# A change to a kernel

A Trainium2 kernel in Tile. Each change is traced through the code before it is run; then its result is given, and at the end why.

## The inputs

From the reference program:

~~~python
D_MODEL = 1024
BATCH = 1
SEQ = 256
DEPTH = 2
GRID_W = 64
CTX_LEN = 256
HEAD_DIM = 64
N_BRANCH = 4
BRANCH_W = 256
MLA_HEADS = 4
MLA_NOPE = 64
MLA_ROPE = 32
MLA_V = 64
MLA_Q_RANK = 256
MLA_KV_RANK = 256
ML_HEADS = 4
ML_HEAD_DIM = 64
ML_CHUNK = 128
WG_HEADS = 4
WG_KV_HEADS = 2
WINDOW = 128
Q_BLOCK = 128
FN_GROUPS = 4
FN_GROUP_W = 64
D_FF = 2816
ROPE_BASE = 10000.0
EPS = 1e-6
IN_SPLITS = (MLA_Q_RANK, MLA_KV_RANK, MLA_ROPE,
             ML_HEADS * ML_HEAD_DIM, ML_HEADS * ML_HEAD_DIM, ML_HEADS * ML_HEAD_DIM, ML_HEADS * ML_HEAD_DIM, 4 * ML_HEADS,
             WG_HEADS * HEAD_DIM, WG_KV_HEADS * HEAD_DIM, WG_KV_HEADS * HEAD_DIM,
             FN_GROUPS * FN_GROUP_W)
D_IN = sum(IN_SPLITS)
kernel_name = "hybrid_dit_mla_mlstm_swa_fnet"
_drawn_inputs = setup_inputs
def setup_inputs(seed: int = 0) -> dict:
    key = jax.random.key(seed)
    ks = jax.random.split(key, 32)
    f32 = jnp.float32
    L, D = DEPTH, D_MODEL
    def nrm(k, shape, scale=1.0):
        return jax.random.normal(k, shape, f32) * scale
    def gain(k, shape):
        return 1.0 + nrm(k, shape, 0.05)
    f_bias = jnp.linspace(3.0, 6.0, ML_HEADS, dtype=f32)
    b_ml_gates = jnp.concatenate([
        nrm(ks[14], (L, ML_HEADS), 0.1),
        f_bias + nrm(ks[15], (L, ML_HEADS), 0.1),
        nrm(ks[16], (L, ML_HEADS), 0.1),
        f_bias + nrm(ks[17], (L, ML_HEADS), 0.1)], axis=-1)
    return {
        "x": nrm(ks[0], (BATCH, SEQ, D)),
        "c": nrm(ks[1], (BATCH, D)),
        "ctx": nrm(ks[2], (BATCH, CTX_LEN, D)),
        "c_ctx": nrm(ks[3], (D,)),
        "w_mod": nrm(ks[4], (L, D, 6 * D), 0.5 * D ** -0.5),
        "b_mod": nrm(ks[5], (L, 6 * D), 0.02),
        "g_pre_mix": gain(ks[6], (L, D)),
        "g_post_mix": gain(ks[7], (L, D)),
        "g_pre_ffn": gain(ks[8], (L, D)),
        "g_post_ffn": gain(ks[9], (L, D)),
        "w_in": nrm(ks[10], (L, D, D_IN), D ** -0.5),
        "g_qa": gain(ks[11], (L, MLA_Q_RANK)),
        "w_uq": nrm(ks[12], (L, MLA_Q_RANK, MLA_HEADS * (MLA_NOPE + MLA_ROPE)), MLA_Q_RANK ** -0.5),
        "g_kva": gain(ks[13], (L, MLA_KV_RANK)),
        "w_ukv": nrm(ks[18], (L, MLA_KV_RANK, MLA_HEADS * (MLA_NOPE + MLA_V)), MLA_KV_RANK ** -0.5),
        "w_ml_conv": nrm(ks[19], (L, 3, 2 * ML_HEADS * ML_HEAD_DIM), 3 ** -0.5),
        "b_ml_gates": b_ml_gates,
        "wg_sink": nrm(ks[20], (L, WG_HEADS), 0.5),
        "w_gate": nrm(ks[21], (L, N_BRANCH, D, D), D ** -0.5),
        "b_gate": nrm(ks[22], (L, N_BRANCH, D), 0.02),
        "w_branch": nrm(ks[23], (L, N_BRANCH, BRANCH_W, D), BRANCH_W ** -0.5),
        "w_out": nrm(ks[24], (L, D, D), D ** -0.5),
        "w_up": nrm(ks[25], (L, D, 2 * D_FF), D ** -0.5),
        "w_ffn_conv": nrm(ks[26], (L, 3, D_FF), 3 ** -0.5),
        "b_ffn_conv": nrm(ks[27], (L, D_FF), 0.02),
        "w_down": nrm(ks[28], (L, D_FF, D), D_FF ** -0.5),
    }
def setup_inputs(seed=0):
    import zlib
    import numpy as np
    out = dict(_drawn_inputs(seed))
    spreads = {}
    factors = {'g_post_ffn': 2.732,
     'g_qa': 8.0,
     'g_kva': 8.0,
     'wg_sink': 8.0,
     'b_gate': 8.0,
     'b_ffn_conv': 7.67}
    for name, (base, spread) in spreads.items():
        noise = np.random.default_rng([zlib.crc32(name.encode()), seed]).standard_normal(out[name].shape)
        drawn = base * np.exp(spread * noise) if base else spread * noise
        out[name] = jnp.asarray(drawn.astype(out[name].dtype))
    for name, factor in factors.items():
        out[name] = (out[name] * factor).astype(out[name].dtype)
    return out
~~~

## The kernel

This version passes the check below. Parts that the changes do not touch are left out, as marked.

~~~python
from contextlib import ExitStack, nullcontext
from itertools import chain
import numpy as np
import concourse.bass as bass
import concourse.tile as tile
from concourse import mybir
from concourse._compat import with_exitstack
F32 = mybir.dt.float32
F32R = mybir.dt.float32r
BF16 = mybir.dt.bfloat16
I32 = mybir.dt.int32
AF = mybir.ActivationFunctionType
ALU = mybir.AluOpType
AX = mybir.AxisListType
D = 1024
KT = D // 128
SEQ = 256
CTX = 256
T = CTX + SEQ
NT = T // 128
L = 2
D_FF = 2816
NF = D_FF // 128
GRID_W = 64
# ... lines 25 to 28 left out
V_BMOD, V_GPRE, V_GPOST, V_GPREF, V_GPOSTF = 0, 48, 56, 64, 72
# ... lines 30 to 33 left out
C_TU, C_TL, C_K = 2048, 2176, 2304
C_MASK, C_N = 2304, 2816
# ... lines 36 to 41 stand in the diff
def constants():
    c = np.zeros((128, C_N), np.float64)
# ... lines 44 to 56 left out
    row, col = (n // GRID_W).astype(np.float32), (n % GRID_W).astype(np.float32)
# ... lines 58 to 65 left out
    wc, ws = tables(16)
# ... lines 67 to 84 left out
def pack(x, c, ctx, c_ctx, w_mod, b_mod, g_pre_mix, g_post_mix, g_pre_ffn, g_post_ffn,
         w_in, g_qa, w_uq, g_kva, w_ukv, w_ml_conv, b_ml_gates, wg_sink,
         w_gate, b_gate, w_branch, w_out, w_up, w_ffn_conv, b_ffn_conv, w_down):
    A = {}
# ... lines 89 to 103 left out
    seg = [w_in[:, :, o[i]:o[i + 1]] for i in range(12)]
# ... lines 105 to 111 left out
        A[n] = t.reshape(L, KT, 128, -1).transpose(0, 2, 1, 3).reshape(L, 128, -1)
# ... lines 113 to 124 left out
    A["wout"] = tiles_fm(w_out)
    up = tiles_fm(w_up).reshape(L, 2, NF, 128, 1024)
    A["wup"] = up.transpose(0, 2, 1, 3, 4)
    A["wdn"] = tiles_fm(w_down)
    return {k: np.ascontiguousarray(v) for k, v in A.items()}
class Net:
    def __init__(self, ctx, tc, A, dbg=None):
        self.tc, self.nc, self.A, self.dbg = tc, tc.nc, A, dbg
        pool = lambda n, **k: ctx.enter_context(tc.tile_pool(name=n, **k))
        self.cp = pool("cp", bufs=1)
# ... lines 135 to 140 left out
        self.ps = pool("ps", bufs=4, space=bass.MemoryType.PSUM)
# ... lines 142 to 145 left out
    def u(self, shape, dt=F32):
        return self.up.tile([128] + list(shape), dt, tag="u", name=self.nm("u"))
    def t2(self, shape, dt=F32, tag="t2", bufs=None):
        tag = {"kwg": "kr", "P": "pp", "PT": "pp", "ytm": "pp", "dg": "pp", "yt": "pp", "cv": "pp"}.get(tag, tag)
        bufs = {"t2": 8, "rs": 2, "kr": 2, "pp": 5, "tg": 2}[tag]
        return self.tp.tile([128] + list(shape), dt, tag=tag, name=self.nm(tag), bufs=bufs)
# ... lines 152 to 155 left out
    def pa(self, shape):
        return self.ps.tile([128] + list(shape), F32, tag="a", name=self.nm("pa"), bufs=5)
# ... lines 158 to 179 stand in the diff
        for i, (ah, al, bh, bl) in enumerate(pairs):
            mm(out, ah, bh, start=i == 0, stop=False)
            mm(out, ah, bl, start=False, stop=False)
            mm(out, al, bh, start=False, stop=i == n - 1)
            yield 3 * bh.shape[-1]
    def mm3(self, out, pairs):
        for _ in self.mm3_steps(out, pairs):
            pass
    def gemm_steps(self, out, w, x, cols, k0=0, m=128, ms=128, off=0):
        wh, wl = w
        pairs = []
        for k, (xh, xl) in enumerate(x):
            s = slice(off + (k0 + k) * ms, off + (k0 + k) * ms + m)
            pairs.append((wh[:, s], wl[:, s], xh[:, cols], xl[:, cols]))
        return self.mm3_steps(out, pairs)
    def gemm(self, *args, **kw):
        for _ in self.gemm_steps(*args, **kw):
            pass
    def fill(self, us):
        self.owed = min(self.owed, 0) + us * 2400
        while self.owed > 0 and self.fillers:
            try:
                self.owed -= next(self.fillers[0])
            except StopIteration:
                self.fillers.pop(0)
    def finish(self, f):
        while f in self.fillers:
            self.fill(1)
        self.owed = 0
    def gemm_tm(self, outs, x, ws, n, kg):
        steps = []
        for tt, out in outs:
            cols = slice(tt * 128, tt * 128 + 128)
# ... lines 213 to 218 left out
    def split(self, hi, lo, src, scale=None):
        nc = self.nc
        if scale is None:
            nc.scalar.copy(hi, src)
            nc.vector.tensor_tensor(lo, src, hi.bitcast(F32), op=ALU.subtract)
        else:
            nc.scalar.activation(hi, src, AF.Copy, scale=scale)
            nc.vector.scalar_tensor_tensor(lo, src, scale, hi.bitcast(F32), op0=ALU.mult, op1=ALU.subtract)
# ... lines 227 to 256 left out
        ps = self.pa([T])
# ... lines 258 to 260 left out
    def sums(self, out, parts, n):
        prev = None
        for j in range(n):
            for i, p in enumerate(parts):
                ins = self.nc.tensor.matmul(out[:, j:j + 1], p[:, j * 128:j * 128 + 128], self.one[:, 0:1], start=i == 0, stop=i == len(parts) - 1)
# ... lines 266 to 279 left out
    def rstd(self, tiles, cols, room):
        n = (cols.stop - cols.start) // 128
        part = self.squares(tiles, cols)
        room(0)
        ps = self.pa([NT])
        self.sums(ps, part, n)
        room(1)
        v = self.sm([16], "nv", bufs=1)[:, :n]
        self.nc.vector.tensor_scalar(v, ps[:, :n], 1.0 / (128 * len(tiles)), EPS, op0=ALU.mult, op1=ALU.add)
        return self.spread(self.rsqrt(v))
    def new_pair(self):
        return tuple(self.hp.tile([128, T], F32R, tag="h", name=self.nm(n)) for n in ("hh", "hl"))
# ... lines 292 to 297 stand in the diff
        t = self.t2([T])
        nc.vector.tensor_tensor(t[:, oc], self.xcols(m, oc), r[:, oc], op=ALU.mult)
        for cs, b in segs:
            a, s = Am[:, m, b:b + 1], Bm[:, m, b:b + 1]
            nc.scalar.activation(hi[:, cs], t[:, cs], AF.Identity, scale=a, bias=s)
            if vector:
# ... lines 304 to 309 stand in the diff
        oc = self.span(segs)
        yg = self.acc[:, m, oc]
        new = [self.t2([T]) for _ in range(3 if more else 1)]
        sq, xy, yy = [t[:, oc] for t in new] if more else (new[0][:, oc], None, None)
        nc.scalar.activation(sq, src[:, oc], AF.Square)
        for cs, b in segs:
# ... lines 316 to 322 stand in the diff
            for p, q in zip(self.run3, new):
                nc.vector.tensor_tensor(p[:, oc], p[:, oc], q[:, oc], op=ALU.add)
        else:
# ... lines 326 to 332 stand in the diff
            self.nc.tensor.matmul(o[:, :p.shape[-1]], self.one[:, :o.shape[0]], p, start=first, stop=not first)
    def post_runs(self, segs):
        self.s0, self.s12 = self.pa([T]), self.pa([T])
        self.post_sums(enumerate([t[:, self.span(segs)] for t in self.run3]), True)
# ... lines 337 to 344 left out
    def post_end(self, segs, more):
        nc = self.nc
        oc = self.span(segs)
        final = oc.stop == T
        w = oc.stop - oc.start
        J = w // 32
        small = lambda t: self.sm([16], t, bufs=1)[:, :J]
        v, p, q, r4 = small("nv"), small("np"), small("nq"), small("nr")
# ... lines 353 to 364 stand in the diff
            if not more:
                return
            s = self.fold(self.s12[0:64], w)
            nc.vector.tensor_tensor(p[32:64], s[32:64], r[32:64], op=ALU.mult)
            nc.vector.scalar_tensor_tensor(q[0:32], s[0:32], 2.0, p[32:64], op0=ALU.mult, op1=ALU.add)
            nc.vector.tensor_tensor(q[0:32], q[0:32], r[0:32], op=ALU.mult)
            nc.vector.scalar_tensor_tensor(v2, q[0:32], 1.0 / D, v2, op0=ALU.mult, op1=ALU.add)
            r2 = self.rsqrt(v2)
            for i in range(4):
                nc.vector.tensor_copy(r4[32 * i:32 * i + 32], r2)
            self.unfold(r4, self.rx[:, oc])
    def closing(self, ws, product, segs, G, more):
        self.rb, self.rx = (self.t2([T], tag="rs") for _ in range(2))
        for i, seg in enumerate(segs):
            cs = seg[0]
# ... lines 380 to 397 stand in the diff
        return self.x[m][:, oc.start - self.xc0:oc.stop - self.xc0]
    def streams(self, c0):
        return [(slice(s, s + 256), 1 if s == 0 else 0) for s in (0, 256) if s >= c0]
    def load_x(self, c0, queue=None):
        nc = self.nc
        self.x, self.xt, self.xc0 = [], [], c0
        n = 2 * T // (T - c0)
        for m in range(0, KT, n):
            t = self.u([n, T - c0])
# ... lines 407 to 416 stand in the diff
        self.vec = [self.cp.tile([128, V_N], F32, tag=f"vec{l}", name=f"vec{l}") for l in range(L)]
        cin = self.cp.tile([128, 16], F32, tag="cin", name="cin")
        self.xms = self.cp.tile([128, T // 32], F32, tag="xms", name="xms")
        self.cs = self.cp.tile([128, KT, 32], F32, tag="cs", name="cs")
        nc.sync.dma_start(out=cin, in_=A["c"])
        nc.sync.dma_start(out=self.vec[0], in_=A["vecs"][0])
        nc.sync.dma_start(out=self.k[:, :256], in_=A["consts"][:, :256])
        self.xd = A["x"]
# ... lines 425 to 430 stand in the diff
        nc, A = self.nc, self.A
        nc.sync.dma_start(out=self.k[:, 256:], in_=A["consts"][:, 256:C_K])
        wm = self.t2([T])
        nc.sync.dma_start(out=wm, in_=A["consts"][:, C_MASK:C_MASK + 512])
        for l in range(1, L):
# ... lines 436 to 440 left out
        self.idb = self.cp.tile([128, 128], BF16, tag="idb", name="idb")
        self.masks = self.cp.tile([128, 4, 128], BF16, tag="masks", name="masks")
        nc.vector.tensor_copy(self.idb, self.ident)
# ... lines 444 to 450 stand in the diff
        mods = self.mods[l]
        todo = [(r, k) for r in rounds for k in range(KT)]
        loaded = []
        def load():
            if todo:
                r, k = todo.pop(0)
                st = self.u([4, 256])
                queue.dma_start(out=st, in_=self.A["wmod"][l, r, k].rearrange("p (g n) -> p g n", g=4))
                loaded.append((r, k, st))
        def steps():
            b = self.vec[l][:, V_BMOD:V_BMOD + 48].unsqueeze(2).to_broadcast([128, 48, 2])
            while loaded or todo:
# ... lines 463 to 472 stand in the diff
                    src = tr.rearrange("p (t c) -> p t c", c=32)[:, :, 0:2]
                    if r < 2:
                        src = src.rearrange("p (s m) t -> p s m t", s=2)
                        for s in range(2):
                            o = slice(8 * s + 4 * r, 8 * s + 4 * r + 4)
                            nc.vector.tensor_tensor(mods[:, o], src[:, s], b[:, o], op=ALU.add)
                    else:
                        o = slice(8 * r, 8 * r + 8)
                        nc.vector.tensor_tensor(mods[:, o], src, b[:, o], op=ALU.add)
# ... lines 482 to 487 stand in the diff
            o = self.cp.tile([128, KT, 2], F32, tag=f"{name}{l}", name=f"{name}{l}")
        n = ms[1] - ms[0]
        g = self.vec[l][:, vcol + ms[0]:vcol + ms[1]].unsqueeze(2).to_broadcast([128, n, 2])
        src = self.mods[l][:, seg * 8 + ms[0]:seg * 8 + ms[1]]
        dst = o[:, ms[0]:ms[1]]
        if plus_one:
            nc.vector.scalar_tensor_tensor(dst, src, 1.0, g, op0=ALU.add, op1=ALU.mult)
        else:
            nc.vector.tensor_tensor(dst, src, g, op=ALU.mult)
        return o
    def shift(self, l, seg):
        return self.mods[l][:, seg * 8:seg * 8 + 8]
# ... lines 500 to 508 left out
        nc.vector.tensor_tensor(dst, src, cos, op=ALU.mult)
        nc.vector.tensor_tensor(dst, dst, t, op=ALU.add)
    def win(self, l, t, h, cols):
        w = self.weights(self.A["win"][l, t], 1024)
        ps = self.pg([T])
        self.gemm(ps[:, cols], w, h, cols)
        return ps
    def win_steps(self, l, t, h, cols):
        w = self.weights(self.A["win"][l, t], 1024)
# ... lines 518 to 526 stand in the diff
        self.tm_steps = chain.from_iterable(self.gemm_tm(tiles[i:i + abreast], h, self.wtm, NA, KA) for i in range(0, NT, abreast))
    def token_major(self, l, h, c0):
        nc = self.nc
        self.vml = self.u([NT, 4, 65])
        self.vwg = self.cp.tile([128, NT, 2, 65], F32, tag="vwg", name=self.nm("vwg"))
# ... lines 532 to 537 left out
        for _ in self.tm_steps:
            pass
        for tt, ps in enumerate(self.tm):
# ... lines 541 to 552 left out
    def fnet(self, l, c0):
# ... lines 554 to 557 left out
        for si, (cs, _) in enumerate(self.streams(c0)):
# ... lines 559 to 567 left out
        for f in range(2):
            pa, pb = self.pa([2, 129]), self.pa([2, 127])
# ... lines 570 to 580 left out
    def chain(self, ins, prev):
        if prev is not None:
            self.tc.add_manual_dep(ins.ins if hasattr(ins, "ins") else ins, prev, mybir.DependencyInfo(
                mybir.DependencyClass.NoSync, mybir.DependencyReason.DATA), reason="one accumulation at a time in a bank")
    def pv(self, O, j, lhs, rhs, prev):
        n = len(lhs)
        for i in range(n):
            ins = self.nc.tensor.matmul(O[:, j], lhs[i], rhs[i], start=i == 0, stop=i == n - 1)
# ... lines 589 to 591 left out
    def to_fm(self, ytm, tt, y, mul=None):
        nc = self.nc
        yh, yl = y
        cs = slice(tt * 128, tt * 128 + 128)
        ps = self.pa([2, 128])
# ... lines 597 to 603 left out
    def attend(self, tts, score, v_of, scale, y, room, sinks=None, masks=None):
# ... lines 605 to 661 left out
        for it in items + [None] * 3:
# ... lines 663 to 672 left out
            self.fill(room[1])
            a = new
    def normed(self, l, src, cols, g, r):
        hi, lo = self.newy()
        for i in range(2):
# ... lines 678 to 683 stand in the diff
        oc = slice(c0, T)
        vec = self.vec[l]
        cq, ckv = self.u([2, T]), self.u([2, T])
# ... lines 687 to 690 left out
        self.fillers.append(qk)
        def queries(i):
            ps = self.win(l, i, h, oc)
            nc.scalar.copy(cq[:, i, oc], ps[:, oc])
# ... lines 695 to 701 stand in the diff
        for tt in range(NT):
            nc.tensor.transpose(pkr[:, tt * 128:tt * 128 + 128], self.krt[:, tt].rearrange("p a b -> p (a b)"), self.ident)
        kr = self.t2([T], tag="kr")[0:96]
        nc.scalar.copy(kr[:, :CTX], pkr[:, :CTX])
# ... lines 706 to 728 left out
        for hd in range(4):
            ps = self.pa([T])
# ... lines 731 to 733 left out
            rows = slice(64, 96) if hd % 2 == 0 else slice(0, 32)
# ... lines 735 to 740 stand in the diff
        self.attend(range(c0 // 128, NT), lambda i, q, k: [(Q[i // 2][rs[i % 2], i % 2, q], K[i // 2][rs[i % 2], i % 2, k])],
                    lambda j, i: V[:, j, i], MLA_SCALE, y, room)
# ... lines 743 to 746 left out
        allc, oc = slice(0, T), slice(c0, T)
# ... lines 748 to 757 left out
        ps = yield from self.win_steps(l, 12, h, allc)
# ... lines 759 to 764 left out
    def window(self, l, h, c0):
# ... lines 766 to 772 left out
        room = (1.5, 1.1) if c0 == 0 else (1.2, 1.0)
# ... lines 774 to 778 left out
    def conv3(self, dst, ps, segs, w, bias=None):
        nc = self.nc
        kw = {} if bias is None else {"bias": bias}
        cs = slice(segs[0].start, segs[-1].stop)
# ... lines 783 to 788 left out
    def mlstm_gates(self, l):
# ... lines 790 to 794 left out
        nc.scalar.activation(e, a, AF.Exp, scale=-1.0)
# ... lines 796 to 815 left out
        for i, (o, lt, r) in enumerate(steps):
            ins = mm(o, lt, r, start=i == 0, stop=i == len(steps) - 1)
# ... lines 818 to 854 left out
        nc.scalar.activation(E, m, AF.Exp, scale=-1.0)
# ... lines 856 to 884 left out
        oc = slice(c0, T)
# ... lines 886 to 890 left out
    def mlstm(self, l, h, c0):
        nc = self.nc
        allc, oc = slice(0, T), slice(c0, T)
# ... lines 894 to 903 left out
        def decays(hd):
            if ctx_out:
                W = [[self.u([2, T])] for _ in range(2)]
# ... lines 907 to 909 left out
            else:
                W = [self.u([NT, T - c0]) for _ in range(2)]
            for d in range(2):
# ... lines 913 to 926 left out
                for j in range(NT):
                    for lo, up in full[d][j]:
                        lo = max(lo, q0)
# ... lines 930 to 932 left out
        def scores(hd, W):
            rows = slice(64 * (hd % 2), 64 * (hd % 2) + 64)
            for j in range(NT):
# ... lines 936 to 940 left out
                for d in range(2):
# ... lines 942 to 949 left out
                    for a, c in merged:
                        cs = slice(a * 128, c * 128)
# ... lines 952 to 954 left out
        def values(hd, W):
            parts = []
            for d in range(2):
                O = self.pa([NT, 65])
# ... lines 959 to 982 left out
        room = (4.0, 0.8, 2.0) if ctx_out else (2.0, 0.4, 1.5)
        self.fill(3)
        W = decays(0)
        for hd in range(4):
# ... lines 987 to 991 left out
            parts = values(hd, W)
            if hd < 3:
                W = decays(hd + 1) if ctx_out else W2
# ... lines 995 to 1003 left out
    def merge(self, l, s, h, y, c0, first):
        nc = self.nc
        oc = slice(c0, T)
        hb = self.hb
        yy = [(y[0][:, i], y[1][:, i]) for i in range(2)]
        for m in range(KT):
            w = self.weights(self.A["wgate"][l, s * KT + m], 1024)
            if m % 4 == 0:
                wb = self.weights(self.A["wbr"][l, s, m // 4], 1024)
            pg = self.pg([T])
            yield from self.gemm_steps(pg[:, oc], w, h, oc)
            tg = self.t2([T], tag="tg", bufs=2)
            nc.scalar.activation(tg[:, oc], pg[:, oc], AF.Tanh, scale=0.5, bias=hb[:, s * KT + m:s * KT + m + 1])
# ... lines 1017 to 1027 stand in the diff
        self.acc = self.cp.tile([128, KT, T], F32, tag="acc", name=self.nm("acc"))
        self.hb = self.sm([32], "hb")
# ... lines 1030 to 1034 left out
        self.fillers.append(self.merge(l, 1, h, ym, c0, False))
        yw = self.window(l, h, c0)
        self.fillers.append(self.merge(l, 2, h, yw, c0, False))
        self.finish(self.fillers[-1])
        if self.dbg:
# ... lines 1040 to 1067 stand in the diff
                    pass
                self.post_tile(ps, m, segs, G, True)
# ... lines 1070 to 1075 stand in the diff
        oc = slice(segs[0].start, segs[-1].stop)
        if j == 0:
            self.first = [[self.pf([T]) for _ in w] for w in self.ahead]
# ... lines 1079 to 1091 stand in the diff
        cv = self.t2([T], tag="cv")
        self.conv3(cv, pa, segs, [vec[:, V_FCONV + NF * i + j:V_FCONV + NF * i + j + 1] for i in range(3)],
                   bias=vec[:, V_FB + j:V_FB + j + 1])
# ... lines 1095 to 1100 stand in the diff
        segs = [cs for cs, _ in self.streams(c0)]
        self.acc = self.cp.tile([128, KT, T], F32, tag="acc", name=self.nm("acc"))
        j0 = 0
        for n in FG:
            g = []
# ... lines 1106 to 1114 stand in the diff
            x = [(t[:, 0], t[:, 1]) for t in g]
            def product(ps, m, w, cs):
                yield from self.gemm_steps(ps[:, cs], w, x, cs)
                y = self.acc[:, m, cs]
                if j0 == 0:
                    nc.scalar.copy(y, ps[:, cs])
                else:
                    nc.vector.tensor_tensor(y, y, ps[:, cs], op=ALU.add)
            product.direct = False
# ... lines 1124 to 1137 stand in the diff
    def between(self, n=1):
        for _ in range(n):
            while self.queue:
                try:
                    next(self.queue[0])
                    break
                except StopIteration:
                    self.queue.pop(0)
    def run(self):
        nc = self.nc
        self.start()
        self.queue, self.fillers, self.owed, self.held, self.mods = [], [], 0, 0, {}
        part = self.squares(self.x, slice(0, T))
        ps = self.pa([T])
# ... lines 1152 to 1154 left out
        rb = self.t2([T], tag="rs")
        self.unfold(self.rsqrt(self.xms), rb)
        h = self.new_h()
        A = None
        self.wtm = []
        mod, load = self.mod_rounds(0, (0, 1), nc.sync)
# ... lines 1161 to 1179 stand in the diff
            c0 = CTX if last else 0
# ... lines 1181 to 1193 stand in the diff
        segs = self.streams(c0)
# ... lines 1195 to 1242 stand in the diff
def tile_net(ctx: ExitStack, tc: tile.TileContext, A, dbg=None):
    with tc.manual_schedule(engines={mybir.EngineType.PE}):
# ... lines 1245 to 1250 left out
    A = {k: nc.dram_tensor(k, v.shape, mybir.dt.from_np(v.dtype), kind="ExternalInput").ap() for k, v in arrays.items()}
# ... lines 1252 to 1257 left out
~~~

## The check

Each version is built for the chip and then run in the instruction-level simulator with its race detector on. The run must end, and the outputs must be finite and agree with the reference within bounds. A version can fail by a data race, a semaphore race, a deadlock, NaN or inf, wrong values, a read of memory that it has not written, or a refusal by the build. The simulator fills memory that was never written with NaN and refuses most reads of bytes that still belong to an earlier tile. Tile gives a tile its slot at its first write; tiles of one tag take their slots in the order in which the code first writes them, while other ready work may be reordered; a deadlock over slots is found when the kernel is built. The race detector takes semaphore waits and drains, with what follows from them, as order. Queue order serves between TensorE's matmuls and transposes, except in the row-tile case below; on another engine it does not order a compute instruction's write after an earlier compute instruction's read, whatever the distance. It also counts as data races, when nothing orders them, two engines on one PSUM bank and 32-partition quadrant, reads included; two matmuls from different row tiles of one tiling mode into one bank and quadrant; and two Pool instructions in which different Q7 cores both read or both write the same 16 partitions, the cores being counted from each operand's start partition. A wait on an engine's compute instruction covers its earlier compute instructions. Most reads of SBUF or PSUM bytes last written under another tensor's name are refused, padding included.

## Change 1, to the kernel above

~~~diff
--- before.py
+++ after.py
@@ -36,6 +36,27 @@
 WMAX = 1024
 FG = (8, 7, 7)
 HOLD = (1, 3)
+HA, HB = 3, 0
+S0 = (0, 1, 2, 3)
+RES = 7
+DEEP = 1
+CF = 1.5
+PAUSE = (4, 0, 0, 4, 2, 2)
+PRIME = (0, 7)
+LOOK = 2
+FF = (0, 0.5, 0)
+WP = (3,)
+RK = 4
+SPLIT = (4, 4)
+SPQ = 0
+F = (0.4, 0.9, 1, 0.4)
+WTM0, WTM1 = {2: 2, 5: 3}, {1: 4}
+FWM = (0, 1, 3, 5)
+FWP = ()
+LO = 6
+FD = (2, 5)
+HOW = (0, 0)
+WPO = (1,)
 NA, NB = 432, 256
 KA, KB = 2, 4
 AHEAD = 2
@@ -158,22 +179,35 @@
     def pf(self, shape):
         self.turn = not getattr(self, "turn", False)
         return self.pa(shape) if self.turn else self.pg(shape)
-    def weights(self, src, cols, ahead=False):
-        nc = self.nc
+    def weights(self, src, cols, ahead=False, pool=False, dve=False):
+        return self.parts(self.staged(src, cols), cols, ahead, pool, dve)
+    def staged(self, src, cols):
         st = self.wp.tile([128, WMAX], F32, tag="st", name=self.nm("st"))
+        self.nc.sync.dma_start(out=st[:, :cols], in_=src)
+        return st
+    def parts(self, st, cols, ahead=False, pool=False, dve=False):
+        nc = self.nc
         if ahead:
             hi, lo = self.u([WMAX], F32R), self.u([WMAX], F32R)
         else:
             hi = self.wp.tile([128, WMAX], F32R, tag="wh", name=self.nm("wh"))
             lo = self.wp.tile([128, WMAX], F32R, tag="wl", name=self.nm("wl"))
-        nc.sync.dma_start(out=st[:, :cols], in_=src)
         held = self.held > 0
         self.held -= 1
         with self.tc.issue_after(self.act) if held else nullcontext():
             nc.scalar.copy(hi[:, :cols], st[:, :cols])
         with self.tc.issue_after(self.res) if held else nullcontext():
-            (nc.gpsimd if ahead or held else nc.vector).tensor_tensor(lo[:, :cols], st[:, :cols], hi.bitcast(F32)[:, :cols], op=ALU.subtract)
+            (nc.gpsimd if (ahead or held or pool) and not dve else nc.vector).tensor_tensor(lo[:, :cols], st[:, :cols], hi.bitcast(F32)[:, :cols], op=ALU.subtract)
         return hi, lo
+    def stream(self, srcs):
+        first = [self.staged(*s) for s in srcs[:LOOK + 1]]
+        yield
+        got = [self.parts(t, n) for t, (_, n) in zip(first, srcs)]
+        yield
+        for i in range(len(srcs)):
+            while len(got) < min(i + 1 + LOOK, len(srcs)):
+                got.append(self.weights(*srcs[len(got)]))
+            yield got[i]
     def mm3_steps(self, out, pairs, n=None):
         mm = self.nc.tensor.matmul
         n = n or len(pairs)
@@ -292,6 +326,9 @@
     def new_h(self):
         return [self.new_pair() for _ in range(KT)]
     def modulate(self, h, m, segs, r, Am, Bm, vector=False):
+        for _ in self.modulate_steps(h, m, segs, r, Am, Bm, vector):
+            pass
+    def modulate_steps(self, h, m, segs, r, Am, Bm, vector=False):
         nc = self.nc
         oc = self.span(segs)
         hi, lo = h[m]
@@ -304,6 +341,7 @@
                 nc.vector.tensor_scalar(t[:, cs], t[:, cs], a, s, op0=ALU.mult, op1=ALU.add)
             else:
                 nc.scalar.activation(t[:, cs], t[:, cs], AF.Identity, scale=a, bias=s)
+        yield
         nc.vector.tensor_tensor(lo[:, oc], t[:, oc], hi.bitcast(F32)[:, oc], op=ALU.subtract)
     def post_tile(self, src, m, segs, G, more):
         nc = self.nc
@@ -316,7 +354,7 @@
             act = nc.scalar.activation(self.acc[:, m, cs], src[:, cs], AF.Identity, scale=G[:, m, b:b + 1])
         if more:
             act = nc.scalar.activation(yy, yg, AF.Square)
-            (nc.gpsimd if m == KT - 1 else nc.vector).tensor_tensor(xy, self.xcols(m, oc), yg, op=ALU.mult)
+            (nc.gpsimd if m == KT - 1 and oc.start == self.xc0 else nc.vector).tensor_tensor(xy, self.xcols(m, oc), yg, op=ALU.mult)
         if m == 0:
             self.run3 = new
         elif m < KT - 1:
@@ -326,7 +364,7 @@
             self.last3 = [t[:, oc] for t in new]
             if oc.stop == T:
                 self.act = getattr(act, "ins", act)
-                self.held = 3
+                self.held = HA
     def post_sums(self, parts, first):
         for i, p in parts:
             o = self.s12[32 * i - 32:32 * i] if i else self.s0
@@ -353,12 +391,17 @@
         v2 = self.xms[0:32, oc.start // 32:oc.stop // 32]
         parts = list(enumerate(self.last3))
         if final:
-            self.fill(0.4)
+            self.fill(F[0])
+            if oc.start > self.xc0:
+                self.post_runs(segs)
+                self.fill(F[1])
         self.post_sums(parts[:1], False)
+        if final:
+            self.fill(F[3])
         self.post_sums(parts[1:], False)
         if final:
-            self.fill(3)
-        with self.tc.manual_schedule(engines={mybir.EngineType.DVE}):
+            self.fill(F[2])
+        with self.in_order():
             nc.vector.tensor_scalar(v, self.fold(self.s0, w), 1.0 / D, EPS, op0=ALU.mult, op1=ALU.add)
             r = self.rsqrt(v)
             self.unfold(r, self.rb[:, oc])
@@ -380,18 +423,32 @@
             for m, w in ws:
                 ps = self.pg([T])
                 for k, _ in enumerate(product(ps, m, w, cs)):
-                    if i and m == ws[0][0] and k == 5:
-                        self.post_end(segs[i - 1:i], more)
-                    if m == KT - 1 and k == 5:
+                    if i and m == ws[0][0]:
+                        if k == 0:
+                            self.post_runs(segs[i - 1:i])
+                        if k == 4:
+                            self.post_end(segs[i - 1:i], more)
+                        if k == 5:
+                            early = segs[i - 1:i]
+                    if len(segs) == 1 and m == KT - 1 and k == 5:
                         self.post_runs([seg])
                 self.post_tile(ps if product.direct else self.acc[:, m], m, [seg], G, more)
-    def residual(self, m, segs):
-        oc = self.span(segs)
-        t, x = self.t2([T]), self.xcols(m, oc)
-        self.nc.gpsimd.tensor_tensor(t[:, oc], self.acc[:, m, oc], self.rb[:, oc], op=ALU.mult)
-        ins = (self.nc.gpsimd if m == 0 else self.nc.vector).tensor_tensor(x, x, t[:, oc], op=ALU.add)
-        if m == 0:
+                if i and m == KT - 2:
+                    for j in range(KT):
+                        self.scale(j, early)
+        if len(segs) > 1:
+            for j in range(RK):
+                self.residual(j, early)
+    def scale(self, m, segs):
+        acc = self.acc[:, m, self.span(segs)]
+        ins = self.nc.gpsimd.tensor_tensor(acc, acc, self.rb[:, self.span(segs)], op=ALU.mult)
+        if m == RES:
             self.res = getattr(ins, "ins", ins)
+    def residual(self, m, segs, dve=False):
+        x = self.xcols(m, self.span(segs))
+        (self.nc.gpsimd if m == 0 and not dve else self.nc.vector).tensor_tensor(x, x, self.acc[:, m, self.span(segs)], op=ALU.add)
+    def in_order(self):
+        return self.tc.manual_schedule(engines={mybir.EngineType.DVE})
     def span(self, segs):
         return slice(segs[0][0].start, segs[-1][0].stop)
     def xcols(self, m, oc):
@@ -407,10 +464,10 @@
             (queue or nc.gpsimd).dma_start(out=t, in_=self.xd[:, m:m + n, c0:])
             self.xt.append(t)
             self.x += [t[:, i] for i in range(n)]
-    def spill(self, m, c0, c1):
+    def spill(self, m, c0, c1, queue=None):
         n = 2 * T // (T - c0)
         if m % n == n - 1:
-            self.nc.gpsimd.dma_start(out=self.xd[:, m - n + 1:m + 1, c1:], in_=self.xt[m // n][:, :, c1 - c0:])
+            (queue or self.nc.gpsimd).dma_start(out=self.xd[:, m - n + 1:m + 1, c1:], in_=self.xt[m // n][:, :, c1 - c0:])
     def start(self):
         nc, A = self.nc, self.A
         self.k = self.cp.tile([128, C_K], F32, tag="k", name="k")
@@ -425,6 +482,10 @@
         self.load_x(0, nc.sync)
         nc.vector.memset(self.cs, 0.0)
         nc.scalar.activation(self.cs[:, :, 0:2], cin.rearrange("p (k t) -> p k t", t=2), AF.Silu)
+        self.col = self.cp.tile([128, 2, 32], F32, tag="col", name="col")
+        nc.vector.memset(self.col, 0.0)
+        for i in range(2):
+            nc.vector.memset(self.col[:, i, i:i + 1], 1.0)
         self.one = self.k[:, C_ONE:C_ONE + 128]
         self.ident = self.k[:, C_ID:C_ID + 128]
     def start2(self):
@@ -444,7 +505,7 @@
         nc.vector.tensor_copy(self.masks, wm.rearrange("p (a b) -> p a b", a=4))
     def kc(self, o, n, p=slice(0, 128)):
         return self.k[p, o:o + n]
-    def mod_rounds(self, l, rounds, queue):
+    def mod_rounds(self, l, rounds, queue, pool=()):
         nc = self.nc
         if rounds[0] == 0:
             self.mods[l] = self.cp.tile([128, 48, 2], F32, tag=f"mod{l}", name=f"mod{l}")
@@ -463,10 +524,21 @@
                 if not loaded:
                     load()
                 r, k, st = loaded.pop(0)
-                if k == 0:
-                    ps = self.pa([256])
-                for g in range(4):
-                    nc.tensor.matmul(ps[32 * g:32 * g + 32], self.cs[:, k], st[:, g], start=k == 0, stop=k == KT - 1)
+                if r in pool:
+                    if k == 0:
+                        sums = [self.u([4, 256]) for _ in range(2 if l < L - 1 or r < 2 else 1)]
+                    for i, t in enumerate(sums):
+                        self.accumulate(t, st, self.cs[:, k, i:i + 1], k == 0, l)
+                    if k == KT - 1:
+                        ps = self.pa([256])
+                        for i, t in enumerate(sums):
+                            for g in range(4):
+                                nc.tensor.matmul(ps[32 * g:32 * g + 32], self.col[:, i], t[:, g], start=i == 0, stop=i == len(sums) - 1)
+                else:
+                    if k == 0:
+                        ps = self.pa([256])
+                    for g in range(4):
+                        nc.tensor.matmul(ps[32 * g:32 * g + 32], self.cs[:, k], st[:, g], start=k == 0, stop=k == KT - 1)
                 if k == KT - 1:
                     tr = self.t2([256], tag="kr")
                     nc.vector.transpose(tr, ps)
@@ -482,6 +554,22 @@
                 load()
                 yield 1200
         return steps(), load
+    def accumulate(self, o, w, c, first, l):
+        nc = self.nc
+        o, w = (t.rearrange("p g n -> p (g n)") for t in (o, w))
+        if first:
+            nc.vector.tensor_scalar(o, w, c, None, op0=ALU.mult)
+        elif HOW[l] == 0:
+            nc.vector.scalar_tensor_tensor(o, w, c, o, op0=ALU.mult, op1=ALU.add)
+        else:
+            for i in range(2):
+                p = self.t2([512])
+                s = slice(512 * i, 512 * i + 512)
+                if HOW[l] == 1:
+                    nc.gpsimd.tensor_scalar(p, w[:, s], c, None, op0=ALU.mult)
+                else:
+                    nc.scalar.activation(p, w[:, s], AF.Copy, scale=c)
+                nc.gpsimd.tensor_tensor(o[:, s], o[:, s], p, op=ALU.add)
     def gain(self, l, seg, vcol, plus_one, name, ms=(0, KT), o=None):
         nc = self.nc
         if o is None:
@@ -518,9 +606,9 @@
         ps = self.pg([T])
         yield from self.gemm_steps(ps[:, cols], w, h, cols)
         return ps
-    def tm_weights(self, l, i, ahead=False):
+    def tm_weights(self, l, i, ahead=False, pool=False):
         name, n, kg, i = ("wta", NA, KA, i) if i < 4 else ("wtb", NB, KB, i - 4)
-        return self.weights(self.A[name][l][:, kg * i * n:kg * (i + 1) * n], kg * n, ahead)
+        return self.weights(self.A[name][l][:, kg * i * n:kg * (i + 1) * n], kg * n, ahead, pool)
     def tm_start(self, h, abreast):
         self.tm = [self.pf([T]) for _ in range(NT)]
         tiles = [(tt, ps[:, :NA]) for tt, ps in enumerate(self.tm)]
@@ -678,6 +766,9 @@
             self.nc.vector.scalar_tensor_tensor(src[:, i, cols], src[:, i, cols], self.vec[l][:, g + i:g + i + 1], r, op0=ALU.mult, op1=ALU.mult)
             self.split(hi[:, i, cols], lo[:, i, cols], src[:, i, cols])
         return [(hi[:, i], lo[:, i]) for i in range(2)]
+    def pause(self, i, c0):
+        self.fill(1.5 + i)
+        self.between(PAUSE[2 * (c0 > 0) + i])
     def mla(self, l, h, c0):
         nc = self.nc
         allc = slice(0, T)
@@ -695,7 +786,7 @@
         rkv = self.rstd([ckv[:, 0], ckv[:, 1]], allc, queries)
         wkv = self.weights(self.A["wukv"][l], 1024)
         kvn = self.normed(l, ckv, allc, V_GKVA, rkv)
-        rq = self.rstd([cq[:, 0], cq[:, 1]], oc, lambda i: self.fill(1.5 + i))
+        rq = self.rstd([cq[:, 0], cq[:, 1]], oc, lambda i: self.pause(i, c0))
         fourier = self.fnet(l, c0)
         next(fourier)
         pkr = self.pa([T])[0:96]
@@ -735,6 +826,7 @@
             self.rows = rows
             self.rope(q[rows, CTX:], ps[rows, CTX:], self.kc(C_MCOS, 256, rows), self.kc(C_MSIN, 256, rows), perm)
         self.fill(2)
+        self.between(PAUSE[4 + (c0 > 0)])
         rs = [slice(0, 96), slice(0, 128)]
         y = self.newy()
         room = (1.5, 1.5) if c0 == 0 else (1.2, 1.2)
@@ -1017,11 +1109,17 @@
             self.between()
             pp = self.pg([T])
             yield from self.gemm_steps(pp[:, oc], wb, yy, oc, ms=512, off=128 * (m % 4))
-            if first:
-                nc.vector.scalar_tensor_tensor(self.acc[:, m, oc], tg[:, oc], 1.0, pp[:, oc], op0=ALU.add, op1=ALU.mult)
-            else:
-                nc.vector.scalar_tensor_tensor(tg[:, oc], tg[:, oc], 1.0, pp[:, oc], op0=ALU.add, op1=ALU.mult)
-                nc.vector.tensor_tensor(self.acc[:, m, oc], self.acc[:, m, oc], tg[:, oc], op=ALU.add)
+            final = s == 2 and c0 > 0
+            with self.in_order() if final and m == KT - 1 else nullcontext():
+                if first:
+                    nc.vector.scalar_tensor_tensor(self.acc[:, m, oc], tg[:, oc], 1.0, pp[:, oc], op0=ALU.add, op1=ALU.mult)
+                else:
+                    nc.vector.scalar_tensor_tensor(tg[:, oc], tg[:, oc], 1.0, pp[:, oc], op0=ALU.add, op1=ALU.mult)
+                    nc.vector.tensor_tensor(self.acc[:, m, oc], self.acc[:, m, oc], tg[:, oc], op=ALU.add)
+                if final:
+                    self.halve(h, m, c0)
+            if final and m in FWM:
+                self.first_weights(l, FWM.index(m))
     def mixer(self, l, h, c0):
         nc = self.nc
         oc = slice(c0, T)
@@ -1040,28 +1138,32 @@
             for n, y in (("yf", yf), ("ya", ya), ("ym", ym), ("yw", yw)):
                 for i, p in enumerate("hl"):
                     self.dbg(f"{n}{p}{l}", y[i].bitcast(F32)[:, :, oc])
-        al = []
+        if c0 > 0:
+            return h
+        al = [self.new_pair() for _ in range(KT)]
         for m in range(KT):
-            a = self.new_pair()
-            self.split(a[0][:, oc], a[1][:, oc], self.acc[:, m, oc], scale=0.5)
-            al.append(a)
+            self.halve(al, m, c0)
         return al
+    def halve(self, al, m, c0):
+        n = slice(0, T - c0)
+        self.split(al[m][0][:, n], al[m][1][:, n], self.acc[:, m, c0:], scale=0.5)
     def project(self, l, al, c0, G, load):
         segs = self.streams(c0)
         oc = slice(c0, T)
-        room = 4 if c0 == 0 else 6
-        self.ahead = [[None, None] for _ in range(AHEAD)]
+        room = 4 if c0 == 0 else LO
         ws = []
         def product(ps, m, w, cs):
-            return self.gemm_steps(ps[:, cs], w, al, cs)
+            return self.gemm_steps(ps[:, cs], w, al, slice(cs.start - c0, cs.stop - c0))
         product.direct = True
         for m in range(KT):
-            w = self.weights(self.A["wout"][l, m], 1024)
+            w = self.weights(self.A["wout"][l, m], 1024, pool=c0 > 0 and m in WPO)
             if m >= KT - room:
                 load()
             i = KT - 2 - 2 * AHEAD
-            if i <= m < KT - 2:
-                self.ahead[(m - i) // 2][(m - i) % 2] = self.weights(self.A["wup"][l, (m - i) // 2, (m - i) % 2], 1024, True)
+            if c0 == 0 and i <= m < KT - 2:
+                self.first_weights(l, m - i)
+            if c0 > 0 and m in FWP:
+                self.first_weights(l, len(FWM) + FWP.index(m))
             if m < KT - HOLD[len(segs) - 1]:
                 ps = self.pf([T])
                 for _ in product(ps, m, w, oc):
@@ -1070,6 +1172,10 @@
             else:
                 ws.append((m, w))
         self.closing(ws, product, segs, G, True)
+    def first_weights(self, l, i):
+        if i == 0:
+            self.ahead = [[] for _ in range(AHEAD)]
+        self.ahead[i // 2].append(self.weights(self.A["wup"][l, i // 2, i % 2], 1024, True, dve=l > 0))
     def ffn_up(self, l, h, j, g, segs):
         nc = self.nc
         vec = self.vec[l]
@@ -1079,13 +1185,13 @@
             for cs in segs:
                 steps = [self.gemm_steps(p[:, cs], w, h, cs) for ps, ws in zip(self.first, self.ahead) for p, w in zip(ps, ws)]
                 for _ in zip(*steps, strict=True):
-                    self.fill(0.5)
+                    self.fill(FF[0])
         if j < AHEAD:
             pa, pv = self.first[j]
         else:
             p = []
             for i in range(2):
-                w = self.weights(self.A["wup"][l, j, i], 1024)
+                w = next(self.ws)
                 p.append(self.pf([T]))
                 self.gemm(p[i][:, oc], w, h, oc)
             pa, pv = p
@@ -1095,6 +1201,15 @@
         nc.scalar.activation(cv[:, oc], cv[:, oc], AF.Silu)
         nc.vector.tensor_tensor(cv[:, oc], cv[:, oc], pv[:, oc], op=ALU.mult)
         self.split(g[:, 0, oc], g[:, 1, oc], cv[:, oc])
+    def ffn_weights(self, l):
+        j0 = 0
+        srcs = []
+        for n in FG:
+            srcs += [(self.A["wup"][l, j, i], 1024) for j in range(max(j0, AHEAD), j0 + n) for i in range(2)]
+            srcs += [(self.A["wdn"][l, m][:, 128 * j0:128 * (j0 + n)], 128 * n) for m in range(KT)]
+            j0 += n
+        self.ws = self.stream(srcs)
+        next(self.ws)
     def ffn(self, l, h, c0, more):
         nc = self.nc
         oc = slice(c0, T)
@@ -1106,9 +1221,10 @@
             for j in range(j0, j0 + n):
                 g.append(self.u([2, T], F32R))
                 self.ffn_up(l, h, j, g[-1], segs)
-                if j == AHEAD - 1 and self.fillers:
+                self.fill(FF[1])
+            if j0 + n == NF:
+                if self.fillers:
                     self.finish(self.fillers[-1])
-            if j0 == 0:
                 G = self.gain(l, 5, V_GPOSTF, False, "G2")
             if j0 + n == NF:
                 self.load_x(c0)
@@ -1124,14 +1240,18 @@
             final = j0 + n == NF
             ws = []
             for m in range(KT):
-                w = self.weights(self.A["wdn"][l, m][:, 128 * j0:128 * (j0 + n)], 128 * n)
+                w = next(self.ws)
                 if not final or m < KT - HOLD[len(segs) - 1]:
                     for _ in product(self.pf([T]), m, w, oc):
                         pass
+                    if m in FD:
+                        self.fill(0.5)
                     if final:
                         self.post_tile(self.acc[:, m], m, self.streams(c0), G, more)
                 else:
                     ws.append((m, w))
+            if final and more:
+                self.wtm = [self.tm_weights(l + 1, i, True) for i in range(2)]
             if final:
                 self.closing(ws, product, self.streams(c0), G, more)
             j0 += n
@@ -1161,19 +1281,19 @@
         for _ in range(8):
             load()
         for r in range(2):
+            self.wtm += [self.tm_weights(0, i, i >= 3) for i in ((0, 1), (2, 3, 4))[r]]
             for k in range(KT):
                 next(mod)
-                if r == 1 and 3 < k:
+                if r == 1 and k in S0:
                     next(self.tm_steps)
             ms = (4 * r, 4 * r + 4)
             A, B = self.gain(0, 1, V_GPRE, True, "A1", ms, A), self.shift(0, 0)
-            self.wtm += [self.tm_weights(0, i, i >= 3) for i in ((0, 1), (2, 3, 4))[r]]
             for m in range(*ms):
                 self.modulate(h, m, self.streams(0), rb, A, B, True)
             if r == 0:
                 self.tm_start(h, NT)
         self.start2()
-        mod, load = self.mod_rounds(0, (2, 3, 4, 5), nc.gpsimd)
+        mod, load = self.mod_rounds(0, (2, 3, 4), nc.gpsimd, (3,))
         self.queue = [mod]
         for l in range(L):
             last = l == L - 1
@@ -1181,13 +1301,18 @@
             if self.dbg:
                 for k in range(KT):
                     self.dbg(f"hh{l}_{k}", h[k][0].bitcast(F32))
+            if last:
+                mod, load = self.mod_rounds(1, (4,), nc.gpsimd)
+                self.queue = [mod]
+            later, self.load = self.mod_rounds(1, (5,) if last else (0, 1, 3), nc.sync, () if last else (1, 3))
             al = self.mixer(l, h, c0)
             while self.queue:
                 self.between()
-            mod, load = self.mod_rounds(1, (4, 5) if last else (0, 1), nc.sync)
-            self.fillers = [mod]
+            self.fillers = [later]
+            if not last:
+                self.fillers.append(self.mod_rounds(0, (5,), nc.sync, (5,))[0])
             with self.tc.manual_schedule(engines={mybir.EngineType.SP}):
-                h = self.channel(l, al, c0, load)
+                h = self.channel(l, al, c0, self.load)
     def channel(self, l, al, c0, load):
         nc = self.nc
         last = l == L - 1
@@ -1195,48 +1320,69 @@
         G = self.gain(l, 2, V_GPOST, False, "G1")
         self.load_x(c0)
         self.project(l, al, c0, G, load)
+        self.ffn_weights(l)
         h = self.new_h()
         self.xd = self.dp.tile([128, KT, T], F32, tag="xd", name=self.nm("xd"))
+        A, B = self.gain(l, 4, V_GPREF, True, "A2"), self.shift(l, 3)
         for seg in segs:
-            if seg is segs[-1]:
-                self.post_end([seg], True)
+            open_steps = []
+            with self.in_order() if last else nullcontext():
                 if last:
-                    self.fill(0.49 * KT)
-            if seg is segs[0]:
-                A, B = self.gain(l, 4, V_GPREF, True, "A2"), self.shift(l, 3)
-            for m in range(KT):
-                self.residual(m, [seg])
-                self.modulate(h, m, [seg], self.rx, A, B)
+                    self.post_end([seg], True)
+                    self.fill(CF)
                 if seg is segs[-1]:
-                    self.spill(m, c0, c0)
+                    for m in range(KT):
+                        self.scale(m, [seg])
+                for m in range(KT):
+                    if seg is not segs[-1] and m == SPLIT[0]:
+                        self.post_end(segs[1:], True)
+                    if seg is segs[-1] or m >= RK:
+                        self.residual(m, [seg], last)
+                    open_steps.append(self.modulate_steps(h, m, [seg], self.rx, A, B))
+                    next(open_steps[-1])
+                    while len(open_steps) > (DEEP if last and m < KT - 1 else 0):
+                        next(open_steps.pop(0), None)
+                    if seg is segs[0] and m == PRIME[len(segs) - 1]:
+                        next(self.ws)
+                    if seg is segs[-1]:
+                        self.spill(m, c0, c0)
         self.ffn(l, h, c0, not last)
         if last:
             self.post_end(segs, False)
+            oc = self.span(segs)
             for m in range(KT):
-                self.residual(m, segs)
+                on = nc.gpsimd if m in (3, 6) else nc.vector
+                acc = self.acc[:, m, oc]
+                on.tensor_tensor(acc, acc, self.rb[:, oc], op=ALU.mult)
+                on.tensor_tensor(self.x[m], self.x[m], acc, op=ALU.add)
                 nc.sync.dma_start(out=self.A["out"][m], in_=self.x[m])
             return None
-        self.wtm = [self.tm_weights(l + 1, i, True) for i in range(2)]
-        mod, load = self.mod_rounds(1, (2, 3), nc.sync)
+        mod, load = self.mod_rounds(1, (2,), nc.sync)
         self.fillers = [mod]
         load()
         h = self.new_h()
         A, B = self.gain(l + 1, 1, V_GPRE, True, "A1"), self.shift(l + 1, 0)
         self.xd = self.dp.tile([128, KT, T], F32, tag="xd", name=self.nm("xd"))
+        self.held = HB
         for seg in segs:
             if seg is segs[-1]:
-                self.post_end([seg], True)
+                for m in range(KT):
+                    self.scale(m, [seg])
             for m in range(KT):
-                self.residual(m, [seg])
+                if seg is not segs[-1] and m == SPLIT[1]:
+                    self.post_end(segs[1:], True)
+                if seg is segs[-1] or m >= RK:
+                    self.residual(m, [seg])
                 self.modulate(h, m, [seg], self.rx, A, B)
                 if seg is segs[-1]:
-                    self.spill(m, c0, CTX)
-                    if m == 0:
-                        self.wtm += [self.tm_weights(l + 1, i) for i in (2, 3, 4)]
+                    self.spill(m, c0, CTX, nc.sync if SPQ else None)
+                i = (WTM0 if seg is segs[0] else WTM1).get(m)
+                if i:
+                    self.wtm.append(self.tm_weights(l + 1, i, pool=i in WP))
         self.tm_start(h, 2)
         for _ in range(2 * KT):
             next(self.tm_steps)
-            self.fill(0.5)
+            self.fill(FF[2])
         self.finish(self.fillers[-1] if self.fillers else None)
         return h
 @with_exitstack
~~~

### Trace

**Step 1. Hunks in order.**
- Constants are added.
- `weights` splits into `staged` (`st`) and `parts` (`wh`/`wl` or `u`), and `stream` is added.
- - The body of `modulate` becomes a generator, `modulate_steps`.
- `post_tile`, `post_sums` and `post_end` are reordered. `closing` gains early `scale`/`residual`, and `residual` loses its `t2`.
- `spill` gets a queue argument.
- New tile `col` (256 bytes per partition).
- `mod_rounds` gets a `pool` path (`u` sums, DVE `accumulate`).
- `mla` gets `pause`.
- In layer 1 `merge` writes the halved `acc` into `h`. `project` indexes from `c0`, and `first_weights` appears.
- `ffn` draws from `self.ws`.
- `run` and `channel` move mod rounds, weights and `post_end`.

**Step 2. Stream protocol.** `ffn_weights` does the first `next`: three staged DMAs. `PRIME=(0, 7)` gives the second: m=7 of segment 0 in layer 0, m=0 in layer 1, once each because of `seg is segs[0]`. Later calls yield `got[i]`. The list per group holds 12, 14, 14 up-weights (j from 2, 8, 15), each followed by 8 down-weights. `ffn` consumes nothing for j=0,1, then two per j, then eight. The orders match. At i=1 one more is made; at the last, `min` stops it. Could three staged tiles block SP if `st` has fewer slots? Its buffer count is not printed. A blocked third DMA needs the first `parts`, which wait for the first DMA, `self.act` and `self.res`. In layer 0 `res` is `scale(7, early)`, already emitted in `closing`. In layer 1 it follows `post_end`, whose fills run 0.4, 0.4 and 1 µs: owed 960→1 step, 720→1 step, 1920→2 steps. Those four use the six `st` loaded in `project` ahead of the staged DMAs. No cycle forms.

**Step 3. `held`.** `self.held = HA` is set at the last `post_tile`. The next three `parts` are the primed ones, and `act` and `res` exist by then. After the layer 0 `ffn`, `self.held = HB` zeroes it before the `WTM0` weights. The early `wtm` pair is built before `closing`, so it is not held.

**Step 4. Sums across segments.** Layer 0, `ws` = m 5, 6, 7. For i=0, `post_tile(7)` leaves `last3` on columns 0:256. For i=1, m=5: k=0 calls `post_runs(segs[0:1])`, k=4 `post_end`, k=5 sets `early`. The `ffn` product has 7 steps, so k reaches 6. Has segment 1 changed `last3`? No: it changes at m=7 of i=1. `run3` also accumulates segment 1 columns later, which are disjoint. For segment 1, `post_end(segs[1:])` at m=4 has oc 256:512, `final`, and `oc.start > self.xc0` (0), so it runs `post_runs` itself. In layer 1 `xc0` is 256, the test is false, and `closing` ran `post_runs([seg])` at k=5 because `len(segs) == 1`. Each sum starts exactly once, before its `start=False` matmuls.

**Step 5. `t2` slots (8).** At `post_tile(5)` of i=1: `run3` 3, old `last3` 3, new 3 make nine. The old three are read by the matmuls emitted at k=4, ahead of that first write, so the ninth waits and goes on. While segment 1 is deferred, six are held and `modulate` takes one at a time, with two left. Layer 1 has run `post_end` before `DEEP = 1` holds an extra one. Nothing jams.

**Step 6. `scale`/`residual`.** Segment 0: scale for all eight at m=6 of i=1, after `rb` is written; residual j=0..3 in `closing`, m=4..7 in the loop. Segment 1: scale after the m=4 `post_end`, residual m=0..7. Each column is scaled and added once. `spill` happens only in the last segment, after both. In layer 1 there is one segment: scale 0..7, residual 0..7 on DVE. The Pool operands are SBUF. Pool `residual(0)` reads what Pool `scale(0)` wrote on the same partitions, so on the same Q7 core, and Tile records the dependency.

**Step 7. `mod_rounds` pool.** The sum is t[p,g,n] = Σk c·st over eight steps. Then `col[:, i]` has a single column of ones, so row 32g+i receives the partition sum and the others zero. i=0 starts and i=1 accumulates in each of four quadrants; `start` clears bits per bank and quadrant as the PSUM page of the Trainium skill states, so the four groups do not disturb one another. `first` writes `o` at k=0, so nothing unwritten is read. With one sum (layer 1, round 3) row 1 is zero, giving wrong context shifts; are they used? Layer 1 has c0=256 and streams only index 0. No use. `HOW=(0, 0)`, so only the DVE branch is live; its operands are SBUF fp32 and `c` is [128,1].

**Step 8. Mod coverage.** Layer 0: 0,1 at start; 2,3,4 in the queue, drained before `channel`; 5 in a filler. Layer 1: 0,1,3 in `later`; 2 after `ffn`; 4 in the queue; 5 in `later`. `finish(self.fillers[-1])` runs before `G = self.gain(l, 5, ...)`, and fillers run front first, so `later` ends too. `A2` reads segment 4 after the queue is drained. `A1` of layer 1 needs 0 and 1: done. Round 2 is finished at the end of `channel`, before G1 of layer 1. All are written before use.

**Step 9. `halve` into `h`.** Layer 1, s=2: it writes `h[m]` columns 0:256, while later m still multiply `h` with `oc` = 256:512. No overlap. Do others read the context columns later? `window` has returned before this merge is appended, and fillers run in order, so earlier readers are already emitted and Tile orders the write after them. `project` reads `slice(cs.start - c0, ...)` = 0:256. In layer 0 c0=0 and separate pairs are used. `in_order` encloses no `yield`.

**Step 10. `first_weights`.** Layer 1: m=0,1,3,5 give i=0..3; layer 0: m=2..5 give 0..3. Each list gets two; `strict=True` holds with equal step counts.

**Step 11. `u` slots.** The count is not printed. Layer 0 `project`: 4 x + 8 ahead + 4 loads = 16, as before. Layer 1: 8+2+6 = 16, as before. Final `ffn` group with early `wtm`: 7+4+4 = 15. First group with sums: 8 + about 4 + 2, after the ahead tiles have gone. Later groups wait only for products emitted earlier.

**Step 12. Start.** With r=1 the steps move to k=0..3: four steps, contraction tiles 0..3, two per `KA` weight: `wtm[0]`, `wtm[1]`, and `h[0..3]` from r=0. `wtm[2]` needs a third `wh` slot or waits for these PE reads, which do not need it. The layer 1 tail likewise holds weights 2, 3, 4.

**Step 13. PSUM.** `pause` can open a mod `pa` inside `rstd`, whose own `ps` needs only DVE afterwards. Layer 1 now carries round 4 through the mixer; the use of the five `a` slots there stands mostly in left-out lines. The layer 0 queue shows the same pattern with more rounds. This is the weakest closure.

**Step 14. Weighing.** No fault was followed to an end. The riskiest new access is `halve` writing `h` while the gates still read it; it is closed by `n = slice(0, T - c0)` against `oc`. What remains is slot pressure in `u` and `wh`, whose counts are unprinted, and in `a`, whose use stands mostly in left-out lines; a deadlock would be the first failure. The forecast is a pass.

Verdict before the run: it passes the check (chance of passing: 77 in 100).

### Result

The version passed the check.

## Why change 1 passed

A near version was refused by the build:

~~~text
ValueError: I-2559: Engine Pool is invalid for TensorScalarPtr instruction. Must be DVE. A scalar_tensor_tensor runs only on the Vector engine (DVE), and the compiler refuses the program. Use nc.vector.scalar_tensor_tensor
  line 230, in fill: self.owed -= next(self.fillers[0])
  line 1093, in merge: self.between()
  line 1230, in between: next(self.queue[0])
  line 531, in steps: nc.gpsimd.scalar_tensor_tensor(o, w, c, o, op0=ALU.mult, op1=ALU.add)
~~~

From that version to this one (the hunks that bear on the fault; 12 others are left out):

~~~diff
--- before.py
+++ after.py
@@ -52,4 +52,10 @@
 F = (0.4, 0.9, 1, 0.4)
 WTM0, WTM1 = {2: 2, 5: 3}, {1: 4}
+FWM = (0, 1, 3, 5)
+FWP = ()
+LO = 6
+FD = (2, 5)
+HOW = (0, 0)
+WPO = (1,)
 NA, NB = 432, 256
 KA, KB = 2, 4
@@ -520,14 +526,8 @@
                 r, k, st = loaded.pop(0)
                 if r in pool:
-                    w = st.rearrange("p g n -> p (g n)")
                     if k == 0:
                         sums = [self.u([4, 256]) for _ in range(2 if l < L - 1 or r < 2 else 1)]
                     for i, t in enumerate(sums):
-                        o = t.rearrange("p g n -> p (g n)")
-                        c = self.cs[:, k, i:i + 1]
-                        if k == 0:
-                            nc.gpsimd.tensor_scalar(o, w, c, None, op0=ALU.mult)
-                        else:
-                            nc.gpsimd.scalar_tensor_tensor(o, w, c, o, op0=ALU.mult, op1=ALU.add)
+                        self.accumulate(t, st, self.cs[:, k, i:i + 1], k == 0, l)
                     if k == KT - 1:
                         ps = self.pa([256])
@@ -555,4 +555,20 @@
                 yield 1200
         return steps(), load
+    def accumulate(self, o, w, c, first, l):
+        nc = self.nc
+        o, w = (t.rearrange("p g n -> p (g n)") for t in (o, w))
+        if first:
+            nc.vector.tensor_scalar(o, w, c, None, op0=ALU.mult)
+        elif HOW[l] == 0:
+            nc.vector.scalar_tensor_tensor(o, w, c, o, op0=ALU.mult, op1=ALU.add)
+        else:
+            for i in range(2):
+                p = self.t2([512])
+                s = slice(512 * i, 512 * i + 512)
+                if HOW[l] == 1:
+                    nc.gpsimd.tensor_scalar(p, w[:, s], c, None, op0=ALU.mult)
+                else:
+                    nc.scalar.activation(p, w[:, s], AF.Copy, scale=c)
+                nc.gpsimd.tensor_tensor(o[:, s], o[:, s], p, op=ALU.add)
     def gain(self, l, seg, vcol, plus_one, name, ms=(0, KT), o=None):
         nc = self.nc
~~~

The change gives `mod_rounds` a per-partition running sum, which breaks most easily at the engine of `scalar_tensor_tensor`.

The near version took the `w*c + o` updates to `nc.gpsimd.scalar_tensor_tensor(o, w, c, o, op0=ALU.mult, op1=ALU.add)` for every `k > 0`. The build stopped there, reached through `merge`, `between` and `steps`: "Engine Pool is invalid for TensorScalarPtr instruction. Must be DVE". The rule comes from the message.

Here `accumulate` replaces those lines. With `HOW = (0, 0)`, `elif HOW[l] == 0:` selects `nc.vector.scalar_tensor_tensor` in both layers, and `first` uses `nc.vector.tensor_scalar`. The operands are two SBUF tensors, `o` and `w`, and the `[128, 1]` slice `self.cs[:, k, i:i + 1]`. The `k == 0` write precedes every accumulating read of `o`.

The `else` branch, which uses Pool or ScalarE, is never entered; its legality is not run. The near version's Pool `tensor_scalar` at `k == 0` was not what the message refused.

Two other points of the trace also hold in the code: `self.col[:, i]` puts each partition sum in row `32g + i`, and `halve` writes `h` columns 0:256 while the layer 1 gates read 256:512.

On a chip. No chip run of this version is shown, and a pass in the simulator leaves that open.

The trace in hindsight. The forecast was right. Step 7 decided it: `HOW=(0, 0)` leaves only the DVE branch live, though it did not name the engine rule. Step 1 says "`post_tile`, `post_sums` and `post_end` are reordered"; `post_sums` has no changed line, and in `post_tile` only the engine test for `xy` changes (`held` is now set from `HA`, still 3), so nothing there is reordered. Step 2 is incomplete: it counts four filler steps before `res`, but `self.fill(CF)` adds 3600 - 480 = 3120, three more, making seven before `scale(7)` is emitted; the seventh uses a load issued after the staged DMAs. `scale` does not need those three. Step 11 skips the layer 1 mixer, where `first_weights` now takes its eight `u` tiles. Steps 2, 11, 12 and 13 rested on left-out slot counts or lines; the pass settles their deadlock doubts for this check. What step 12 calls the layer 1 tail is the end of `channel` for layer 0, which makes the weights of layer 1; layer 1 itself returns before that code.

To carry over. When arithmetic moves between engines, check each instruction's engine on the branch the constants select: the build accepts `scalar_tensor_tensor` on DVE only, not on Pool.
